# A change to a kernel

A Trainium2 kernel in Tile for eight cores. Each change is traced through the code before it is run; then its result is given, and at the end why.

## The inputs

From the reference program:

~~~python
D_MODEL = 1024
BATCH = 1
SEQ = 128
DEPTH = 1
DEC_BATCH = 1
DEC_SEQ = 1024
PAST_LEN = 128
GRID_W = 64
F_WIDTH = D_MODEL
F_GROUPS = 4
F_GROUP_W = F_WIDTH // F_GROUPS
D_INNER = 2 * D_MODEL
SSD_HEAD_DIM = 64
SSD_HEADS = D_INNER // SSD_HEAD_DIM
SSD_GROUPS = 8
D_STATE = 128
CONV_K = 3
CONV_DIM = D_INNER + 2 * SSD_GROUPS * D_STATE
CHUNK = 128
EPS = 1e-6
IN_WIDTH = 2 * F_WIDTH + D_INNER + CONV_DIM + 2 * SSD_HEADS + 2 * D_MODEL
kernel_name = "hybrid_fnet_ssd_prefix_diffusion_step"
_drawn_inputs = setup_float32
def setup_float32(seed: int = 0) -> dict:
    key = jax.random.key(0)
    ks = jax.random.split(key, 26)
    nrm = lambda k, shape, s: jax.random.normal(k, shape, jnp.float32) * s
    def dt_bias(k):
        u = jax.random.uniform(k, (DEPTH, SSD_HEADS), jnp.float32)
        dt0 = jnp.exp(u * (math.log(0.1) - math.log(0.001)) + math.log(0.001))
        return dt0 + jnp.log(-jnp.expm1(-dt0))
    st_shape = (DEC_BATCH, DEPTH, SSD_HEADS, SSD_HEAD_DIM, D_STATE)
    return {
        "x_prompt": nrm(ks[0], (BATCH, SEQ, D_MODEL), 1.0),
        "x_sample": nrm(ks[1], (DEC_BATCH, DEC_SEQ, D_MODEL), 1.0),
        "c": nrm(ks[2], (DEC_BATCH, D_MODEL), 1.0),
        "state_ssd_fwd": nrm(ks[3], st_shape, 0.05),
        "state_ssd_bwd": nrm(ks[4], st_shape, 0.05),
        "c_ctx": nrm(ks[5], (D_MODEL,), 1.0),
        "ada_w": nrm(ks[6], (DEPTH, D_MODEL, 3 * D_MODEL), 0.5 * D_MODEL ** -0.5),
        "ada_b": nrm(ks[7], (DEPTH, 3 * D_MODEL), 0.02),
        "pre_norm_w": 1.0 + nrm(ks[8], (DEPTH, D_MODEL), 0.1),
        "post_norm_w": 1.0 + nrm(ks[9], (DEPTH, D_MODEL), 0.1),
        "w_in": nrm(ks[10], (DEPTH, D_MODEL, IN_WIDTH), D_MODEL ** -0.5),
        "conv_w": nrm(ks[11], (DEPTH, CONV_K, CONV_DIM), CONV_K ** -0.5),
        "conv_b": nrm(ks[12], (DEPTH, CONV_DIM), 0.02),
        "dt_bias_fwd": dt_bias(ks[13]),
        "dt_bias_bwd": dt_bias(ks[14]),
        "a_log_fwd": jnp.log(jax.random.uniform(ks[15], (DEPTH, SSD_HEADS), jnp.float32, 1.0, 16.0)),
        "a_log_bwd": jnp.log(jax.random.uniform(ks[16], (DEPTH, SSD_HEADS), jnp.float32, 1.0, 16.0)),
        "d_skip": 1.0 + nrm(ks[17], (DEPTH, SSD_HEADS), 0.1),
        "ssd_norm_w": 1.0 + nrm(ks[18], (DEPTH, D_INNER), 0.1),
        "fnet_w": nrm(ks[19], (DEPTH, F_WIDTH, F_WIDTH), F_WIDTH ** -0.5),
        "w_branch_f": nrm(ks[20], (DEPTH, F_WIDTH, D_MODEL), F_WIDTH ** -0.5),
        "w_branch_s": nrm(ks[21], (DEPTH, D_INNER, D_MODEL), D_INNER ** -0.5),
        "w_out": nrm(ks[22], (DEPTH, D_MODEL, D_MODEL), D_MODEL ** -0.5),
    }
def setup_float32(seed=0):
    import zlib
    import numpy as np
    out = dict(_drawn_inputs(seed))
    spreads = {}
    factors = {}
    for name, (base, spread) in spreads.items():
        noise = np.random.default_rng([zlib.crc32(name.encode()), seed]).standard_normal(out[name].shape)
        drawn = base * np.exp(spread * noise) if base else spread * noise
        out[name] = __import__('jax').numpy.asarray(drawn.astype(out[name].dtype))
    for name, factor in factors.items():
        out[name] = (out[name] * factor).astype(out[name].dtype)
    return out
def setup_inputs():
    return {k: jnp.asarray(v).astype(jnp.bfloat16) for k, v in setup_float32(0).items()}
~~~

## The kernel

This version passes the check below. Lines that stand in the diff are not repeated here, as marked.

~~~python
import numpy as np
# ... lines 2 to 13 stand in the diff
    return np.ascontiguousarray(a).astype(ml_dtypes.bfloat16)
def _tables():
    i = np.arange(128)
    ident = np.eye(128)
    le = (i[:, None] <= i[None, :]).astype(np.float64)
    ge = (i[:, None] >= i[None, :]).astype(np.float64)
    gt = (i[:, None] > i[None, :]).astype(np.float64)
    lt = (i[:, None] < i[None, :]).astype(np.float64)
    ones = np.ones((128, 128))
    lp = 2 * np.pi * ((i[:, None] * i[None, :]) % 128) / 128
    np_ = 1.0 / np.sqrt(128 * 256)
    consts = np.stack([ident, le, ge, gt, lt, ones, np.cos(lp) * np_, -np.sin(lp) * np_], axis=1)
    w = np.arange(256)
    cs = np.zeros((2, 256, 129))
    for h in range(2):
        k = 64 * h + np.arange(64)
        th = 2 * np.pi * ((w[:, None] * k[None, :]) % 256) / 256
        cs[h, :, 0:64] = np.cos(th)
        cs[h, :, 64] = np.cos(2 * np.pi * ((w * (128 + 64 * h)) % 256) / 256)
        cs[h, :, 65:129] = np.sin(th)
    cs8 = np.stack([cs[g % 2] for g in range(8)])
    t, u = np.arange(1024), np.arange(576)
    th = 2 * np.pi * ((4 * (t // 64)[:, None] * (u // 64)[None, :] + (t % 64)[:, None] * (u % 64)[None, :]) % 64) / 64
    n = 1.0 / 512
    tab = np.stack([np.cos(th) * n, -np.sin(th) * n])
    return _bf(consts), _bf(cs8), _bf(tab)
def kernel(tc, ins, outs):
    nc = tc.nc
    v, a, g, pe, sy = nc.vector, nc.scalar, nc.gpsimd, nc.tensor, nc.sync
    consts_np, cs_np, tab_np = _tables()
    consts_d = nc.inline_tensor(consts_np, name="k_consts")
    cs_d = nc.inline_tensor(cs_np, name="k_cs")
    tab_d = nc.inline_tensor(tab_np, name="k_tab")
    pid = sy.partition_id()
    win = ins["w_in"][0].rearrange("(k p) n -> p k n", p=128)
    ncd = nc.allow_non_contiguous_dma(reason="narrow weight columns")
    with ncd, tc.sbuf_pool(name="sb", bufs=1) as sb, tc.psum_pool(name="ps", bufs=1) as ps:
        def T(shape, name, tag=None, dtype=BF, bufs=1):
            return sb.tile(list(shape), dtype, name=name, tag=tag or name, bufs=bufs)
        def mmt(dtype=F32, shape=(128, 512)):
            return ps.tile(list(shape), dtype, name="mm", tag="mm", bufs=3)
        def tpt(shape):
# ... lines 56 to 61 stand in the diff
        ones = cst[:, 5, :]
        hT = T([128, 8, 1152], "hT")
        ada_all = T([128, 8, 6], "ada_all", dtype=F32)
        s1 = T([128, 8, 2], "s1", dtype=F32)
        sh = T([128, 8, 2], "sh", dtype=F32)
        xT = T([128, 4, 1152], "xT")
        xsB = T([128, 9, 384], "xsB")
        sz = T([128, 9, 256], "sz")
        dt = T([128, 9, 8], "dt", dtype=F32)
        da = T([128, 9, 8], "da")
        ecs = T([128, 9, 8], "ecs", dtype=F32)
        cd = T([128, 9, 8], "cd", dtype=F32)
        wdec = T([128, 9, 8], "wdec", dtype=F32)
        nh = T([128, 16], "nh", dtype=F32)
        parf = T([128, 64], "parf", dtype=F32)
        v.memset(nh[:], -0.5)
        xall = T([128, 9, 1024], "xall", "A")
        xsrc = [ins["x_sample"][0, 128 * t:128 * t + 128, :] for t in range(8)] + [ins["x_prompt"][0]]
        cT = T([128, 8, 2], "cT")
        load(cT[:, :, 0], ins["c"][0].rearrange("(p a) -> p a", a=8))
        load(cT[:, :, 1], ins["c_ctx"].rearrange("(p a) -> p a", a=8))
        for t in range(2):
            load(xall[:, t, :], xsrc[t])
        adw = T([128, 8, 384], "adw", "T6")
        load(adw[:], ins["ada_w"][0].rearrange("(p a) n -> p a n", a=8)[:, :, bass.ds(pid * 384, 384)])
        load(cst[:, 0:1, :], consts_d[:, 0:1, :])
        adr = T([3, 128], "adr")
# ... lines 89 to 120 stand in the diff
        load(wdt[:, :, 0:4], win[:, :, bass.ds(pid * 4 + 8192, 4)])
        load(wdt[:, :, 4:8], win[:, :, bass.ds(pid * 4 + 8224, 4)])
        load(wx[:, :, 256:384], win[:, :, bass.ds(pid * 128 + 6144, 128)])
        load(wx[:, :, 0:256], win[:, :, bass.ds(pid * 256 + 4096, 256)])
        hrow = T([1, 20], "hrow")
        for o, n in ((0, "dt_bias_fwd"), (4, "dt_bias_bwd"), (8, "a_log_fwd"), (12, "a_log_bwd"), (16, "d_skip")):
            load(hrow[:, o:o + 4], ins[n][:, bass.ds(pid * 4, 4)])
        load(wx[:, :, 384:512], win[:, :, bass.ds(pid * 128 + 7168, 128)])
        load(prow[16:18, :], ins["ssd_norm_w"][0, bass.ds(pid * 256, 256)].rearrange("(b p) -> b p", p=128))
        cw, cb = ins["conv_w"][0], ins["conv_b"][0]
        for b in range(2):
            load(prow[18 + 3 * b:21 + 3 * b, :], cw[:, bass.ds(pid * 256 + 128 * b, 128)])
        load(prow[24:27, :], cw[:, bass.ds(pid * 128 + 2048, 128)])
        load(prow[27:30, :], cw[:, bass.ds(pid * 128 + 3072, 128)])
        load(prow[30:32, :], cb[bass.ds(pid * 256, 256)].rearrange("(b p) -> b p", p=128))
        load(prow[32:33, :], cb[bass.ds(pid * 128 + 2048, 128)].unsqueeze(0))
        load(prow[33:34, :], cb[bass.ds(pid * 128 + 3072, 128)].unsqueeze(0))
        wz = T([128, 8, 256], "wz", "T4")
        load(wz[:], win[:, :, bass.ds(pid * 256 + 2048, 256)])
        wu = T([128, 8, 256], "wu", "T4a")
        load(wu[:], win[:, :, bass.ds((pid // 2) * 256, 256)])
        cs = T([128, 2, 129], "cs")
        load(cs[:], cs_d[bass.ds(pid, 1), :, :].rearrange("o (b p) n -> p (o b) n", p=128))
# ... lines 144 to 185 stand in the diff
        dp = ps.tile([128, 9, 8], F32, name="sc", tag="sc", bufs=1)
        for t in range(9):
            for k in range(8):
                pe.matmul(dp[:, t, :], lhsT=hT[:, k, 128 * t:128 * t + 128], rhs=wdt[:, k, :], start=k == 0, stop=k == 7)
        dr = T([128, 9, 8], "dr", dtype=F32)
        v.tensor_tensor(out=dr[:], in0=dp[:], in1=parf[:, 34:42].unsqueeze(1).broadcast_to([128, 9, 8]), op=OP.add)
        nx = T([128, 9, 8], "nx", dtype=F32)
        v.scalar_tensor_tensor(out=nx[:], in0=dr[:], scalar=-1.0, in1=dr[:], op0=OP.mult, op1=OP.min)
        ex = T([128, 9, 8], "ex", dtype=F32)
        a.activation(ex[:], nx[:], ACT.Exp)
        ln = T([128, 9, 8], "ln", dtype=F32)
        a.activation(ln[:], ex[:], ACT.Ln, bias=1.0)
        v.scalar_tensor_tensor(out=dt[:], in0=dr[:], scalar=0.0, in1=ln[:], op0=OP.max, op1=OP.add)
# ... lines 199 to 206 stand in the diff
            pe.matmul(cp[:, j, :], lhsT=cst[:, lm, :], rhs=daf, start=True, stop=True)
        cpv = cp[:].rearrange("p j (c h) -> p j c h", h=8)
        edc = T([128, 9, 8], "edc", dtype=F32)
        a.activation(ecs[:, :, 0:4], cpv[:, 0, :, 0:4], ACT.Exp)
        a.activation(ecs[:, :, 4:8], cpv[:, 1, :, 4:8], ACT.Exp)
        a.activation(cd[:], cpv[:, 2], ACT.Exp)
        a.activation(edc[:, :, 0:4], cpv[:, 3, :, 0:4], ACT.Exp)
        a.activation(edc[:, :, 4:8], cpv[:, 4, :, 4:8], ACT.Exp)
        v.tensor_tensor(out=wdec[:], in0=edc[:], in1=dt[:], op=OP.mult)
# ... lines 216 to 252 stand in the diff
            for k in range(8):
                pe.transpose(tp[:, k, :], wu[:, k, 128 * b:128 * b + 128], ident)
            a.copy(wuT[:, b, :], tp[:].rearrange("p k n -> p (k n)"))
        WF = T([128, 8, 129], "WF")
        for k0, n in ((0, 3), (3, 3), (6, 2)):
            m = mmt()
            for k in range(k0, k0 + n):
                o = 129 * (k - k0)
                for b in range(2):
                    pe.matmul(m[:, o:o + 129], lhsT=wuT[:, b, 128 * k:128 * k + 128], rhs=cs[:, b, :], start=b == 0, stop=b == 1)
            v.tensor_copy(out=WF[:, k0:k0 + n, :], in_=m[:, 0:129 * n].rearrange("p (k n) -> p k n", k=n))
        for c in (8, 0, 7, 1, 6, 2, 5, 3, 4):
            tp = tpt((128, 3, 128))
            for b in range(3):
                pe.transpose(tp[:, b, :], xT[:, b, 128 * c:128 * c + 128], ident)
            a.copy(xsB[:, c, :], tp[:].rearrange("p b n -> p (b n)"))
        for t2 in (4, 0, 1, 2, 3):
            nt = 2 if t2 < 4 else 1
            m = mmt()
            for tt in range(nt):
                t = 2 * t2 + tt
                for k in range(8):
                    pe.matmul(m[:, 256 * tt:256 * tt + 256], lhsT=hT[:, k, 128 * t:128 * t + 128], rhs=wz[:, k, :], start=k == 0, stop=k == 7)
            a.activation(sz[:, 2 * t2:2 * t2 + nt, :].rearrange("p t n -> p (t n)"), m[:, 0:256 * nt], ACT.Silu)
        s0 = T([128, 2, 256], "s0")
        tp = tpt((128, 4, 128))
        for d in range(2):
            for b in range(2):
                pe.transpose(tp[:, 2 * d + b, :], st_in[:, d, b, :], ident)
        a.copy(s0[:].rearrange("p d n -> p (d n)"), tp[:].rearrange("p b n -> p (b n)"))
        CS = T([128, 2, 8, 256], "CS", "T8")
        stt = T([128, 4, 128], "stt", "st")
        def heads(ap):
            return ap.rearrange("p d (r q) -> p d r q", r=4)
        def bc64(ap):
            return ap.rearrange("p (d r) -> p d r", d=2).unsqueeze(3).broadcast_to([128, 2, 4, 64])
        for c in (8, 0, 7, 1, 6, 2, 5, 3, 4):
            xv = xsB[:, c, 0:256].rearrange("p (r q) -> p r q", r=4)
            xw = T([128, 2, 256], "xw", bufs=2)
            v.tensor_tensor(out=heads(xw[:]), in0=xv.unsqueeze(1).broadcast_to([128, 2, 4, 64]), in1=bc64(wdec[:, c, :]), op=OP.mult)
            st = ps.tile([128, 512], F32, name="yo", tag="yo", bufs=1)
            if c < 8:
                pe.matmul(st[:], lhsT=xsB[:, c, 256:384], rhs=xw[:].rearrange("p d n -> p (d n)"), start=True, stop=True)
                a.copy(CS[:, 0, c, :], st[:, 0:256])
                a.copy(CS[:, 1, 7 - c, :], st[:, 256:512])
            else:
                for d in range(2):
# ... lines 300 to 305 stand in the diff
        for j in range(7):
            prev = s0[:] if j == 0 else CS[:, :, j - 1, :]
            tm = T([128, 2, 256], "tm", bufs=1)
            v.tensor_tensor(out=heads(tm[:]), in0=heads(prev), in1=cdx[:, :, j, :].unsqueeze(3).broadcast_to([128, 2, 4, 64]), op=OP.mult)
            v.tensor_tensor(out=CS[:, :, j, :], in0=tm[:], in1=CS[:, :, j, :], op=OP.add)
        tab = T([128, 2, 8, 576], "tab", "A")
        for j in range(2):
            load(tab[:, j], tab_d[j].rearrange("(k p) n -> p k n", p=128))
        wg = T([128, 8, 384], "wg")
        for j, o in enumerate((1024, 8256, 9280)):
            load(wg[:, :, 128 * j:128 * j + 128], win[:, :, bass.ds(pid * 128 + o, 128)])
        fw = T([128, 8, 1024], "fw", "W", bufs=3)
        fsrc = ins["fnet_w"][0].rearrange("(q k) n -> k q n", k=256)
        fdst = fw[:].rearrange("p (q h) n -> p q h n", h=2)
        for h in range(2):
            load(fdst[0:64, :, h, :], fsrc[64 * h:64 * h + 64])
            load(fdst[64:65, :, h, :], fsrc[128 + 64 * h:129 + 64 * h])
            load(fdst[65:128, :, h, :], fsrc[193 - 64 * h:256 - 64 * h])
        def big(name, src, tag="W", bufs=3):
            w = T([128, 8, 1024], name, tag, bufs=bufs)
            load(w[:], src.rearrange("(k p) n -> p k n", p=128))
            return w
        wbf = big("wbf", ins["w_branch_f"][0])
        wbs0 = big("wbs0", ins["w_branch_s"][0, 0:1024, :])
        lA = T([128, 9, 128], "lA")
        lB = T([128, 9, 128], "lB")
        for t0 in (0, 3, 6):
            m = mmt()
            for t in range(t0, t0 + 3):
                o = 129 * (t - t0)
                for k in range(8):
                    pe.matmul(m[:, o:o + 129], lhsT=hT[:, k, 128 * t:128 * t + 128], rhs=WF[:, k, :], start=k == 0, stop=k == 7)
            mv = m[:, 0:387].rearrange("p (t n) -> p t n", t=3)
            ts_ = slice(t0, t0 + 3)
            a.copy(lA[:, ts_, 0:65], mv[:, :, 0:65])
            a.copy(lA[:, ts_, 65:128], mv[:, :, 63:0:-1])
            a.copy(lB[:, ts_, 0:64], mv[:, :, 65:129])
            a.activation(lB[:, ts_, 64:65], mv[:, :, 65:66], ACT.Copy, scale=-1.0)
            a.activation(lB[:, ts_, 65:128], mv[:, :, 128:65:-1], ACT.Copy, scale=-1.0)
        f_s = T([128, 8, 144], "f_s", "c1")
        f_r = T([128, 8, 144], "f_r", "c2")
        m = mmt()
        pe.matmul(m[:, 0:128], lhsT=lA[:, 8, :], rhs=cst[:, 6, :], start=True, stop=False)
        pe.matmul(m[:, 0:128], lhsT=lB[:, 8, :], rhs=cst[:, 7, :], start=False, stop=True)
        for t in range(8):
            pe.matmul(m[:, 128:192], lhsT=lA[:, t, :], rhs=tab[:, 0, t, 512:576], start=t == 0, stop=False)
            pe.matmul(m[:, 128:192], lhsT=lB[:, t, :], rhs=tab[:, 1, t, 512:576], start=False, stop=t == 7)
        a.copy(f_s[:, :, 128:144], m[:, 0:128].rearrange("p (s t) -> p s t", s=8))
        a.copy(f_s[:, 4, 0:64], m[:, 128:192])
        mq, mp = mmt(), mmt()
        for t in range(8):
            pe.matmul(mq[:], lhsT=lB[:, t, :], rhs=tab[:, 1, t, 0:512], start=t == 0, stop=t == 7)
        for t in range(8):
            pe.matmul(mp[:], lhsT=lA[:, t, :], rhs=tab[:, 0, t, 0:512], start=t == 0, stop=t == 7)
        q = T([128, 8, 64], "q", "T2", dtype=F32, bufs=4)
        a.copy(q[:].rearrange("p r c -> p (r c)"), mq[:])
        mpr = mp[:].rearrange("p (r c) -> p r c", c=64)
        v.tensor_tensor(out=f_s[:, 0:4, 0:128], in0=mp[:].rearrange("p (s t) -> p s t", s=4), in1=q[:].rearrange("p (s h) c -> p s (h c)", h=2), op=OP.add)
        for par, ro, hi in ((1, 64, 3), (2, 0, 4)):
            for co, ci in ((slice(1, 64), slice(63, 0, -1)), (slice(0, 1), slice(0, 1))):
                o = f_s[:, 7:hi:-1, ro + co.start:ro + co.stop]
                v.tensor_tensor(out=o, in0=mpr[:, par:8:2, ci], in1=q[:, par:8:2, ci], op=OP.subtract)
        with tc.collective(replica_groups=GROUPS, shared_outs=[f_r[:]], sems=1) as cc:
            inc = cc.remote_dma_broadcast_einops(f_r[:], f_s[:], remote_sem=cc.sems[0], rearrange="R p S c -> S p R c")
            cc.wait_inc(cc.sems[0], inc, acquire=[f_r[:]])
        wbs1 = big("wbs1", ins["w_branch_s"][0, 1024:2048, :], "A", 1)
        g_s = T([128, 8, 3, 144], "g_s", "T6")
        g_r = T([128, 8, 3, 144], "g_r")
        def gate_unit(j):
            for lo, n in ((0, 512), (512, 512), (1024, 128)):
                m = mmt()
                for k in range(8):
                    pe.matmul(m[:, 0:n], lhsT=wg[:, k, 128 * j:128 * j + 128], rhs=hT[:, k, lo:lo + n], start=k == 0, stop=k == 7)
                if lo < 1024:
                    dst = g_s[:, lo // 128:lo // 128 + 4, j, 0:128]
                    s_ = 4
                else:
                    dst = g_s[:, :, j, 128:144]
                    s_ = 8
                mv = m[:, 0:n].rearrange("p (s t) -> p s t", s=s_)
                a.activation(dst, mv, ACT.Silu if j == 0 else ACT.Tanh, scale=1.0 if j == 0 else 0.5)
        def gate_exchange():
# ... lines 388 to 398 stand in the diff
            xdt = T([128, 2, 256], "xdt", bufs=3)
            g.tensor_tensor(out=heads(xdt[:]), in0=xv.unsqueeze(1).broadcast_to([128, 2, 4, 64]), in1=bc64(dt[:, c, :]), op=OP.mult)
            xsD = T([128, 256], "xsD", bufs=2)
            g.tensor_tensor(out=xsD[:].rearrange("p (r q) -> p r q", r=4), in0=xv, in1=parf[:, 50:54].unsqueeze(2).broadcast_to([128, 4, 64]), op=OP.mult)
            scp = ps.tile([128, 128], F32, name="sc", tag="sc", bufs=1)
            pe.matmul(scp[:], lhsT=xT[:, 2, cs_], rhs=xT[:, 3, cs_], start=True, stop=True)
            SF = T([128, 2, 128], "SF", bufs=2)
            v.tensor_tensor(out=SF[:], in0=scp[:].unsqueeze(1).broadcast_to([128, 2, 128]), in1=masks, op=OP.mult)
            G = T([128, 2, 4, 128], "G", "raw", bufs=2)
            v.tensor_tensor(out=G[:], in0=SF[:].unsqueeze(2).broadcast_to([128, 2, 4, 128]), in1=E[:, c].unsqueeze(1).broadcast_to([128, 2, 4, 128]), op=OP.mult)
            yp = ps.tile([128, 256], F32, name="y", tag="y", bufs=1)
            pe.matmul(yp[:], lhsT=ident, rhs=xsD[:], start=True, stop=False)
            for d in range(2):
                for r in range(4):
                    pe.matmul(yp[:, 64 * r:64 * r + 64], lhsT=G[:, d, r, :], rhs=xdt[:, d, 64 * r:64 * r + 64], start=False, stop=(c == 8 and d == 1 and r == 3))
            if c < 8:
                yo = ps.tile([128, 512], F32, name="yo", tag="yo", bufs=1)
                pe.matmul(yo[:, 0:256], lhsT=xT[:, 3, cs_], rhs=s0[:, 0, :] if c == 0 else CS[:, 0, c - 1, :], start=True, stop=True)
                pe.matmul(yo[:, 256:512], lhsT=xT[:, 3, cs_], rhs=s0[:, 1, :] if c == 7 else CS[:, 1, 6 - c, :], start=True, stop=True)
                ty = T([128, 2, 256], "ty", bufs=2)
                v.tensor_tensor(out=ty[:].rearrange("p d (r q) -> p (d r) q", r=4), in0=yo[:].rearrange("p (h q) -> p h q", h=8),
                                in1=ecs[:, c, :].unsqueeze(2).broadcast_to([128, 8, 64]), op=OP.mult)
                pe.matmul(yp[:], lhsT=ident, rhs=ty[:, 0, :], start=False, stop=False)
                pe.matmul(yp[:], lhsT=ident, rhs=ty[:, 1, :], start=False, stop=True)
            yz = T([128, 256], "yz", bufs=2)
            v.tensor_tensor(out=yz[:], in0=yp[:], in1=sz[:, c, :], op=OP.mult)
            yj = T([128, 256], "yj", bufs=1)
            a.activation(yj[:], yz[:], ACT.Square, accum_out=yss[:, c:c + 1])
            v.tensor_scalar(out=yms[:, c:c + 1], in0=yss[:, c:c + 1], scalar1=1.0 / 256, scalar2=EPS, op0=OP.mult, op1=OP.add)
            g.tensor_tensor(out=yrs[:, c:c + 1], in0=yms[:, c:c + 1], in1=nh[:, 0:1], op=OP.pow)
            yn = T([128, 256], "yn", bufs=2)
            v.tensor_scalar(out=yn[:], in0=yz[:], scalar1=yrs[:, c:c + 1], scalar2=None, op0=OP.mult)
            tp = tpt((128, 2, 128))
            for b in range(2):
                pe.transpose(tp[:, b, :], yn[:, 128 * b:128 * b + 128], ident)
            for b in range(2):
                if c < 8:
                    a.activation(y_s[:, c, b, 0:128], tp[:, b, :], ACT.Copy, scale=parf[:, 16 + b:17 + b])
                else:
# ... lines 438 to 450 stand in the diff
        for c_ in range(2):
            for hf in range(2):
                m = mmt()
# ... lines 454 to 477 stand in the diff
        load(pown[:], ins["x_prompt"][0, bass.ds(pid * 16, 16), :])
        y_r = T([128, 8, 2, 144], "y_r", "T4")
        with tc.collective(replica_groups=GROUPS, shared_outs=[y_r[:]], sems=1) as cc:
            inc = cc.remote_dma_broadcast_einops(y_r[:].rearrange("p r j c -> p r (j c)"), y_s[:].rearrange("p r j c -> p r (j c)"), remote_sem=cc.sems[0], rearrange="R p S c -> S p R c")
            cc.wait_inc(cc.sems[0], inc, acquire=[y_r[:]])
        def ev_s(n0, cnt, m):
            t_ = T([128, 3, 144], "mst", "T1", bufs=2)
            v.scalar_tensor_tensor(out=t_[:, 0:cnt, :], in0=g_r[:, n0:n0 + cnt, 2, :], scalar=1.0, in1=m, op0=OP.add, op1=OP.mult)
            v.tensor_tensor(out=mt[:, n0:n0 + cnt, :], in0=t_[:, 0:cnt, :], in1=mf[:, n0:n0 + cnt, :], op=OP.add)
        proj(lambda k: (wbs0 if k < 8 else wbs1)[:, k % 8], [y_r[:, k // 2, k % 2, :] for k in range(16)], ev_s)
        osb = T([128, 1024], "osb", "T2", bufs=4)
        psb = T([16, 1024], "psb", "lB")
        oss = T([128, 8], "oss", dtype=F32)
        for P, lo, xres, res, c_, o in ((128, 0, xown, osb, 0, 0), (16, 128, pown, psb, 1, 4)):
            ms_ = []
# ... lines 493 to 499 stand in the diff
            v.tensor_tensor(out=oss[0:P, o + 2:o + 3], in0=oss[0:P, o:o + 1], in1=oss[0:P, o + 1:o + 2], op=OP.add)
            v.tensor_scalar(out=oss[0:P, o + 2:o + 3], in0=oss[0:P, o + 2:o + 3], scalar1=1.0 / 1024, scalar2=4 * EPS, op0=OP.mult, op1=OP.add)
            g.tensor_tensor(out=oss[0:P, o + 3:o + 4], in0=oss[0:P, o + 2:o + 3], in1=nh[0:P, 0:1], op=OP.pow)
            for hf in range(2):
                sl_ = slice(512 * hf, 512 * hf + 512)
# ... lines 505 to 516 stand in the diff
~~~

## The check

Each version is built for the chip and then run in the instruction-level simulator with its race detector on. The run must end, and the outputs must be finite and agree with the reference within bounds. A version can fail by a data race, a semaphore race, a deadlock, NaN or inf, wrong values, a read of memory that it has not written, or a refusal by the build. The simulator fills memory that was never written with NaN and refuses most reads of bytes that still belong to an earlier tile. Tile gives a tile its slot at its first write; tiles of one tag take their slots in the order in which the code first writes them, while other ready work may be reordered; a deadlock over slots is found when the kernel is built.

## Change 1, to the kernel above

~~~diff
--- before.py
+++ after.py
@@ -2,12 +2,14 @@
 import ml_dtypes
 import concourse.bass as bass
 from concourse import mybir
+from concourse.libnrt import PhysicalAddress, get_dma_mask_from_physical, logical_to_physical_core_id
 F32 = mybir.dt.float32
 BF = mybir.dt.bfloat16
 ACT = mybir.ActivationFunctionType
 OP = mybir.AluOpType
 GROUPS = [list(range(8))]
 EPS = 1e-6
+ENG = mybir.EngineType
 def input_shard_spec():
     return {}
 def _bf(a):
@@ -56,6 +58,21 @@
             return ps.tile(list(shape), BF, name="tp", tag="tp", bufs=1)
         def load(t, src):
             sy.dma_start(out=t, in_=src)
+        def gather0(bufs, pieces):
+            with tc.collective(replica_groups=GROUPS, shared_outs=bufs, sems=1, alternate_barrier_sems=True) as cc:
+                for arm in tc.SwitchCoreId([ENG.Pool], n=256):
+                    rank = arm.logical % 8
+                    base = arm.logical - rank
+                    phys = [logical_to_physical_core_id(base + r, arm.node_id_4, trn_type="TRN2") for r in range(8)]
+                    masks_ = [get_dma_mask_from_physical(p, phys[0]) for p in phys]
+                    if rank:
+                        pa = PhysicalAddress.from_phys(phys[0])
+                        for dst, src in pieces:
+                            cc.remote_dma(dst(rank), src, remote_sem=cc.sems[0], pid=pa.pnc, routing_id=pa.rid, dma_engine_mask=masks_[rank])
+                    else:
+                        cc.wait_entry_barrier(synchronizes=bufs)
+                        total = len(pieces) * sum(bin(m_).count("1") for m_ in masks_[1:])
+                        cc.wait_inc(cc.sems[0], total, acquire=bufs)
         cst = T([128, 8, 128], "cst")
         ident = cst[:, 0, :]
         masks = cst[:, 1:3, :]
@@ -89,32 +106,91 @@
         load(adr[:], ins["ada_b"][0, bass.ds(pid * 384, 384)].rearrange("(j p) -> j p", p=128))
         for t in range(2, 5):
             load(xall[:, t, :], xsrc[t])
-        th = T([128, 16], "th", dtype=F32)
-        cf = cT[:].rearrange("p a c -> p (a c)")
-        a.activation(th[:], cf, ACT.Tanh, scale=0.5)
-        sc_c = T([128, 8, 2], "sc_c")
-        t1 = T([128, 16], "t1", dtype=F32)
-        v.scalar_tensor_tensor(out=t1[:], in0=th[:], scalar=1.0, in1=cf, op0=OP.add, op1=OP.mult)
-        v.tensor_scalar(out=sc_c[:].rearrange("p a c -> p (a c)"), in0=t1[:], scalar1=0.5, scalar2=None, op0=OP.mult)
-        tp = tpt((128, 4))
-        pe.transpose(tp[:, 0:3], adr[:], ident[0:3, 0:3])
-        adb = T([128, 3], "adb", dtype=F32)
-        v.tensor_copy(out=adb[:], in_=tp[:, 0:3])
-        ap_ = mmt()
-        for j in range(3):
-            for k in range(8):
-                pe.matmul(ap_[:, 2 * j:2 * j + 2], lhsT=adw[:, k, 128 * j:128 * j + 128], rhs=sc_c[:, k, :], start=k == 0, stop=k == 7)
-        ada = T([128, 3, 2], "ada", dtype=F32)
-        v.tensor_tensor(out=ada[:], in0=ap_[:, 0:6].rearrange("p (j c) -> p j c", j=3), in1=adb[:].unsqueeze(2).broadcast_to([128, 3, 2]), op=OP.add)
-        with tc.collective(replica_groups=GROUPS, shared_outs=[ada_all[:]], sems=1) as cc:
-            inc = cc.remote_dma_broadcast_einops(ada_all[:], ada[:].rearrange("p j c -> p (j c)"), remote_sem=cc.sems[0], repeat="R p f -> S p R f")
-            cc.wait_inc(cc.sems[0], inc, acquire=[ada_all[:]])
-        v.tensor_copy(out=xall[:, 5:9, 0:1].rearrange("p t o -> p (t o)"), in_=ada[:].rearrange("p j c -> p (j c)")[:, 0:4])
         prow = T([34, 128], "prow")
         load(prow[0:8, :], ins["pre_norm_w"][0].rearrange("(k p) -> k p", p=128))
         load(prow[8:16, :], ins["post_norm_w"][0].rearrange("(k p) -> k p", p=128))
-        for t in range(5, 9):
-            load(xall[:, t, :], xsrc[t])
+        ss = T([128, 9], "ss", dtype=F32)
+        rs = T([128, 9], "rs", dtype=F32)
+        ms = T([128, 9], "ms", dtype=F32)
+        dg = T([128, 9, 128], "dg", "lA")
+        def stat(t):
+            jk = T([128, 1024], "jk", "T2", bufs=4)
+            if t % 2 == 0:
+                a.activation(jk[:], xall[:, t, :], ACT.Square, accum_out=ss[:, t:t + 1])
+            else:
+                v.tensor_tensor_reduce(out=jk[:], in0=xall[:, t, :], in1=xall[:, t, :], scale=1.0, scalar=0.0, op0=OP.mult, op1=OP.add, accum_out=ss[:, t:t + 1])
+        def rstd(t0, t1_):
+            sl_ = slice(t0, t1_)
+            v.tensor_scalar(out=ms[:, sl_], in0=ss[:, sl_], scalar1=1.0 / 1024, scalar2=EPS, op0=OP.mult, op1=OP.add)
+            g.tensor_tensor(out=rs[:, sl_], in0=ms[:, sl_], in1=nh[:, 0:t1_ - t0], op=OP.pow)
+        def diag(t0, t1_):
+            for t in range(t0, t1_):
+                v.tensor_scalar(out=dg[:, t, :], in0=ident, scalar1=rs[:, t:t + 1], scalar2=None, op0=OP.mult)
+        def xpose(k, t0, t1_, cnd):
+            m = mmt()
+            for t in range(t0, t1_):
+                pe.matmul(m[:, 128 * (t - t0):128 * (t - t0) + 128], lhsT=xall[:, t, 128 * k:128 * k + 128], rhs=dg[:, t, :], start=True, stop=True)
+            o = hT[:, k, 128 * t0:128 * t1_]
+            i_ = m[:, 0:128 * (t1_ - t0)]
+            if k % 2 == 0:
+                a.activation(o, i_, ACT.Identity, scale=s1[:, k, cnd:cnd + 1], bias=sh[:, k, cnd:cnd + 1])
+            else:
+                v.tensor_scalar(out=o, in0=i_, scalar1=s1[:, k, cnd:cnd + 1], scalar2=sh[:, k, cnd:cnd + 1], op0=OP.mult, op1=OP.add)
+        with tc.manual_schedule(engines={ENG.DVE, ENG.Activation, ENG.PE}):
+            th = T([128, 16], "th", dtype=F32)
+            cf = cT[:].rearrange("p a c -> p (a c)")
+            a.activation(th[:], cf, ACT.Tanh, scale=0.5)
+            sc_c = T([128, 8, 2], "sc_c")
+            t1 = T([128, 16], "t1", dtype=F32)
+            v.scalar_tensor_tensor(out=t1[:], in0=th[:], scalar=1.0, in1=cf, op0=OP.add, op1=OP.mult)
+            v.tensor_scalar(out=sc_c[:].rearrange("p a c -> p (a c)"), in0=t1[:], scalar1=0.5, scalar2=None, op0=OP.mult)
+            stat(0)
+            stat(1)
+            ap_ = mmt()
+            for j in range(3):
+                for k in range(8):
+                    pe.matmul(ap_[:, 2 * j:2 * j + 2], lhsT=adw[:, k, 128 * j:128 * j + 128], rhs=sc_c[:, k, :], start=k == 0, stop=k == 7)
+            tp = tpt((128, 4))
+            pe.transpose(tp[:, 0:3], adr[:], ident[0:3, 0:3])
+            adb = T([128, 3], "adb", dtype=F32)
+            v.tensor_copy(out=adb[:], in_=tp[:, 0:3])
+            ada = T([128, 3, 2], "ada", dtype=F32)
+            v.tensor_tensor(out=ada[:], in0=ap_[:, 0:6].rearrange("p (j c) -> p j c", j=3), in1=adb[:].unsqueeze(2).broadcast_to([128, 3, 2]), op=OP.add)
+            with tc.collective(replica_groups=GROUPS, shared_outs=[ada_all[:]], sems=1) as cc:
+                inc = cc.remote_dma_broadcast_einops(ada_all[:], ada[:].rearrange("p j c -> p (j c)"), remote_sem=cc.sems[0], repeat="R p f -> S p R f")
+                cc.wait_inc(cc.sems[0], inc, acquire=[ada_all[:]])
+            v.tensor_copy(out=xall[:, 5:9, 0:1].rearrange("p t o -> p (t o)"), in_=ada[:].rearrange("p j c -> p (j c)")[:, 0:4])
+            for t in range(5, 9):
+                load(xall[:, t, :], xsrc[t])
+            rstd(0, 2)
+            stat(2)
+            stat(3)
+            diag(0, 2)
+            rstd(2, 4)
+            tp = tpt((128, 16))
+            pe.transpose(tp[:, 0:16], prow[0:16, :], ident[0:16, 0:16])
+            v.tensor_copy(out=parf[:, 0:16], in_=tp[:, 0:16])
+            adv = ada_all[:].rearrange("p r (j c) -> p (r j) c", c=2)
+            v.tensor_copy(out=sh[:], in_=adv[:, 0:8, :])
+            v.scalar_tensor_tensor(out=s1[:], in0=adv[:, 8:16, :], scalar=1.0, in1=parf[:, 0:8].unsqueeze(2).broadcast_to([128, 8, 2]), op0=OP.add, op1=OP.mult)
+            diag(2, 4)
+            stat(4)
+            for k in range(8):
+                xpose(k, 0, 4, 0)
+                if k == 3:
+                    stat(5)
+                    stat(6)
+                    rstd(4, 6)
+                if k == 5:
+                    diag(4, 6)
+                    stat(7)
+                    stat(8)
+                    rstd(6, 9)
+            diag(6, 9)
+            for k in range(8):
+                xpose(k, 4, 8, 0)
+            for k in range(8):
+                xpose(k, 8, 9, 1)
         load(cst[:, 1:8, :], consts_d[:, 1:8, :])
         wdt = T([128, 8, 8], "wdt")
         wx = T([128, 8, 512], "wx", "T8")
@@ -144,42 +220,10 @@
         st_in = T([128, 2, 2, 128], "st_in", "st")
         for d, n in enumerate(("state_ssd_fwd", "state_ssd_bwd")):
             load(st_in[:, d], ins[n][0, 0].rearrange("h p n -> (h p) n")[bass.ds(pid * 256, 256), :].rearrange("(b p) n -> p b n", p=128))
-        ss = T([128, 9], "ss", dtype=F32)
-        rs = T([128, 9], "rs", dtype=F32)
-        ms = T([128, 9], "ms", dtype=F32)
-        dg = T([128, 9, 128], "dg", "lA")
-        for t0, t1_ in ((0, 2), (2, 4), (4, 6), (6, 9)):
-            for t in range(t0, t1_):
-                jk = T([128, 1024], "jk", "T2", bufs=4)
-                if t % 2 == 0:
-                    a.activation(jk[:], xall[:, t, :], ACT.Square, accum_out=ss[:, t:t + 1])
-                else:
-                    v.tensor_tensor_reduce(out=jk[:], in0=xall[:, t, :], in1=xall[:, t, :], scale=1.0, scalar=0.0, op0=OP.mult, op1=OP.add, accum_out=ss[:, t:t + 1])
-            sl_ = slice(t0, t1_)
-            v.tensor_scalar(out=ms[:, sl_], in0=ss[:, sl_], scalar1=1.0 / 1024, scalar2=EPS, op0=OP.mult, op1=OP.add)
-            g.tensor_tensor(out=rs[:, sl_], in0=ms[:, sl_], in1=nh[:, 0:t1_ - t0], op=OP.pow)
-            for t in range(t0, t1_):
-                v.tensor_scalar(out=dg[:, t, :], in0=ident, scalar1=rs[:, t:t + 1], scalar2=None, op0=OP.mult)
-        tp = tpt((128, 16))
-        pe.transpose(tp[:, 0:16], prow[0:16, :], ident[0:16, 0:16])
-        v.tensor_copy(out=parf[:, 0:16], in_=tp[:, 0:16])
-        adv = ada_all[:].rearrange("p r (j c) -> p (r j) c", c=2)
-        v.tensor_copy(out=sh[:], in_=adv[:, 0:8, :])
-        v.scalar_tensor_tensor(out=s1[:], in0=adv[:, 8:16, :], scalar=1.0, in1=parf[:, 0:8].unsqueeze(2).broadcast_to([128, 8, 2]), op0=OP.add, op1=OP.mult)
-        for t0, t1_, cnd in ((0, 4, 0), (4, 8, 0), (8, 9, 1)):
-            for k in range(8):
-                m = mmt()
-                for t in range(t0, t1_):
-                    pe.matmul(m[:, 128 * (t - t0):128 * (t - t0) + 128], lhsT=xall[:, t, 128 * k:128 * k + 128], rhs=dg[:, t, :], start=True, stop=True)
-                o = hT[:, k, 128 * t0:128 * t1_]
-                i_ = m[:, 0:128 * (t1_ - t0)]
-                if k % 2 == 0:
-                    a.activation(o, i_, ACT.Identity, scale=s1[:, k, cnd:cnd + 1], bias=sh[:, k, cnd:cnd + 1])
-                else:
-                    v.tensor_scalar(out=o, in0=i_, scalar1=s1[:, k, cnd:cnd + 1], scalar2=sh[:, k, cnd:cnd + 1], op0=OP.mult, op1=OP.add)
         tp = tpt((128, 34))
         pe.transpose(tp[:, 0:34], prow[0:34, :], ident[0:34, 0:34])
-        v.tensor_copy(out=parf[:, 16:34], in_=tp[:, 16:34])
+        v.tensor_copy(out=parf[:, 16:18], in_=tp[:, 16:18])
+        v.tensor_scalar(out=parf[:, 18:34], in0=tp[:, 18:34], scalar1=0.5, scalar2=None, op0=OP.mult)
         m = ps.tile([128, 512], F32, name="sc", tag="sc", bufs=1)
         pe.matmul(m[:, 0:20], lhsT=ones[0:1, :], rhs=hrow[:], start=True, stop=True)
         v.tensor_copy(out=parf[:, 34:54], in_=m[:, 0:20])
@@ -199,8 +243,6 @@
         ea = T([128, 8], "ea", dtype=F32)
         a.activation(ea[:], parf[:, 42:50], ACT.Exp)
         v.scalar_tensor_tensor(out=da[:], in0=dt[:], scalar=-1.0, in1=ea[:].unsqueeze(1).broadcast_to([128, 9, 8]), op0=OP.mult, op1=OP.mult)
-        daf32 = T([128, 9, 8], "daf32", dtype=F32)
-        v.tensor_copy(out=daf32[:], in_=da[:])
         cp = ps.tile([128, 5, 72], F32, name="sc", tag="sc", bufs=1)
         daf = da[:].rearrange("p c h -> p (c h)")
         for j, lm in enumerate((1, 2, 5, 3, 4)):
@@ -216,37 +258,42 @@
         E = T([128, 9, 4, 128], "E")
         for i, c in enumerate((8, 0, 7, 1, 6, 2, 5, 3, 4)):
             rh = T([128, 2, 4, 128], "rh", "T2", bufs=4)
-            if i % 3 == 1:
-                g.tensor_tensor(out=rh[:], in0=masks.unsqueeze(2).broadcast_to([128, 2, 4, 128]),
-                                in1=da[:, c, :].rearrange("p (d r) -> p d r", d=2).unsqueeze(3).broadcast_to([128, 2, 4, 128]), op=OP.mult)
-            else:
-                for d in range(2):
-                    for r in range(4):
-                        v.tensor_scalar(out=rh[:, d, r, :], in0=masks[:, d, :], scalar1=daf32[:, c, 4 * d + r:4 * d + r + 1], scalar2=None, op0=OP.mult)
+            (v if i % 3 == 0 else g).tensor_tensor(
+                out=rh[:], in0=masks.unsqueeze(2).broadcast_to([128, 2, 4, 128]),
+                in1=da[:, c, :].rearrange("p (d r) -> p d r", d=2).unsqueeze(3).broadcast_to([128, 2, 4, 128]), op=OP.mult)
             sg = ps.tile([128, 512], F32, name="sg", tag="sg", bufs=1)
             pe.matmul(sg[:], lhsT=cst[:, 3, :], rhs=rh[:, 0].rearrange("p r l -> p (r l)"), start=True, stop=False)
             pe.matmul(sg[:], lhsT=cst[:, 4, :], rhs=rh[:, 1].rearrange("p r l -> p (r l)"), start=False, stop=True)
             a.activation(E[:, c].rearrange("p r l -> p (r l)"), sg[:], ACT.Exp)
         wcols = ((18, 19, 20), (21, 22, 23), (24, 25, 26), (27, 28, 29))
-        for blk in (2, 0, 1, 3):
-            raw = T([128, 1156], "raw", bufs=2)
-            v.memset(raw[:, 0:1], 0.0)
-            v.memset(raw[:, 1025:1027], 0.0)
-            v.memset(raw[:, 1155:1156], 0.0)
-            for lo, n, o in ((0, 512, 1), (512, 512, 513), (1024, 128, 1027)):
-                m = mmt()
-                for k in range(8):
-                    pe.matmul(m[:, 0:n], lhsT=wx[:, k, 128 * blk:128 * blk + 128], rhs=hT[:, k, lo:lo + n], start=k == 0, stop=k == 7)
-                a.copy(raw[:, o:o + n], m[:, 0:n])
+        raws = {}
+        segs = ((0, 512, 1), (512, 512, 513), (1024, 128, 1027))
+        for blk, sg_ in ((2, 0), (0, 0), (2, 1), (2, 2), (0, 1), (0, 2), (1, 0), (1, 1), (1, 2), (3, 0), (3, 1), (3, 2)):
+            if sg_ == 0:
+                raw = T([128, 1156], "raw", bufs=2)
+                v.memset(raw[:, 0:1], 0.0)
+                v.memset(raw[:, 1025:1027], 0.0)
+                v.memset(raw[:, 1155:1156], 0.0)
+                raws[blk] = raw
+            raw = raws[blk]
+            lo, n, o = segs[sg_]
+            m = mmt()
+            for k in range(8):
+                pe.matmul(m[:, 0:n], lhsT=wx[:, k, 128 * blk:128 * blk + 128], rhs=hT[:, k, lo:lo + n], start=k == 0, stop=k == 7)
+            a.copy(raw[:, o:o + n], m[:, 0:n])
+            if sg_ < 2:
+                continue
             w0, w1, w2 = wcols[blk]
             c1 = T([128, 1154], "c1")
-            v.tensor_scalar(out=c1[:], in0=raw[:, 0:1154], scalar1=parf[:, w0:w0 + 1], scalar2=None, op0=OP.mult)
+            v.tensor_scalar(out=c1[:], in0=raw[:, 0:1154], scalar1=parf[:, w0:w0 + 1], scalar2=parf[:, 30 + blk:31 + blk], op0=OP.mult, op1=OP.add)
             c2 = T([128, 1154], "c2")
             v.scalar_tensor_tensor(out=c2[:], in0=raw[:, 1:1155], scalar=parf[:, w1:w1 + 1], in1=c1[:], op0=OP.mult, op1=OP.add)
             c3 = T([128, 1154], "c3")
             v.scalar_tensor_tensor(out=c3[:], in0=raw[:, 2:1156], scalar=parf[:, w2:w2 + 1], in1=c2[:], op0=OP.mult, op1=OP.add)
-            a.activation(xT[:, blk, 0:1024], c3[:, 0:1024], ACT.Silu, bias=parf[:, 30 + blk:31 + blk])
-            a.activation(xT[:, blk, 1024:1152], c3[:, 1026:1154], ACT.Silu, bias=parf[:, 30 + blk:31 + blk])
+            ct = T([128, 1154], "ct", "c1")
+            a.activation(ct[:], c3[:], ACT.Tanh)
+            for p0, q0, n in ((0, 0, 1024), (1026, 1024, 128)):
+                v.scalar_tensor_tensor(out=xT[:, blk, q0:q0 + n], in0=ct[:, p0:p0 + n], scalar=1.0, in1=c3[:, p0:p0 + n], op0=OP.add, op1=OP.mult)
         wuT = T([128, 2, 1024], "wuT", "T4b")
         for b in range(2):
             tp = tpt((128, 8, 128))
@@ -300,6 +347,14 @@
                     for b in range(2):
                         pe.matmul(st[:, 256 * d + 128 * b:256 * d + 128 * b + 128], lhsT=xw[:, d, 128 * b:128 * b + 128], rhs=xsB[:, c, 256:384], start=True, stop=True)
                 a.copy(stt[:].rearrange("p b n -> p (b n)"), st[:])
+        sd = nc.dram_tensor("s_gather", [8, 128, 512], BF)
+        gather0([sd[:, :, :]], [(lambda r: sd[r], stt[:].rearrange("p b n -> p (b n)"))])
+        with tc.If(pid == 0):
+            for d in range(2):
+                for b in range(2):
+                    so = outs[2 + d][0, 0].rearrange("(R b r) p n -> b R (r p) n", R=8, b=2)[b]
+                    sy.dma_start(out=so[0], in_=stt[:, 2 * d + b, :])
+                    sy.dma_start(out=so[1:8], in_=sd[1:8, :, 128 * (2 * d + b):128 * (2 * d + b) + 128])
         cdx = T([128, 2, 8, 4], "cdx", dtype=F32)
         v.tensor_copy(out=cdx[:, 0], in_=cd[:, 0:8, 0:4])
         v.tensor_copy(out=cdx[:, 1], in_=cd[:, 7::-1, 4:8])
@@ -388,11 +443,32 @@
             with tc.collective(replica_groups=GROUPS, shared_outs=[g_r[:]], sems=1) as cc:
                 inc = cc.remote_dma_broadcast_einops(g_r[:].rearrange("p r j c -> p r (j c)"), g_s[:].rearrange("p r j c -> p r (j c)"), remote_sem=cc.sems[0], rearrange="R p S c -> S p R c")
                 cc.wait_inc(cc.sems[0], inc, acquire=[g_r[:]])
+        NB = ((0, 3), (3, 3), (6, 2))
+        def proj(ws, rhs, evac):
+            nk = len(rhs)
+            for n0, cnt in NB:
+                m = mmt()
+                for i in range(cnt):
+                    n = n0 + i
+                    for k in range(nk):
+                        pe.matmul(m[:, 144 * i:144 * i + 144], lhsT=ws(k)[:, 128 * n:128 * n + 128], rhs=rhs[k], start=k == 0, stop=k == nk - 1)
+                evac(n0, cnt, m[:, 0:144 * cnt].rearrange("p (n t) -> p n t", n=cnt))
+        f1 = T([128, 8, 144], "f1", "c3")
+        mf = T([128, 8, 144], "mf", "c1")
+        mt = T([128, 8, 144], "mt", "c3")
+        wref = {}
+        def fnet_unit():
+            proj(lambda k: fw[:, k], [f_r[:, k, :] for k in range(8)],
+                 lambda n0, cnt, m: v.tensor_tensor(out=f1[:, n0:n0 + cnt, :], in0=m, in1=g_r[:, n0:n0 + cnt, 0, :], op=OP.mult))
+            wref["wo"] = big("wo", ins["w_out"][0])
+        def branch_unit():
+            proj(lambda k: wbf[:, k], [f1[:, k, :] for k in range(8)],
+                 lambda n0, cnt, m: v.scalar_tensor_tensor(out=mf[:, n0:n0 + cnt, :], in0=g_r[:, n0:n0 + cnt, 1, :], scalar=1.0, in1=m, op0=OP.add, op1=OP.mult))
         y_s = T([128, 8, 2, 144], "y_s", "T4a")
         yss = T([128, 9], "yss", dtype=F32)
         yms = T([128, 9], "yms", dtype=F32)
         yrs = T([128, 9], "yrs", dtype=F32)
-        units = {3: lambda: gate_unit(0), 4: lambda: gate_unit(1), 2: lambda: gate_unit(2), 5: gate_exchange}
+        units = {3: lambda: gate_unit(0), 4: lambda: gate_unit(1), 2: lambda: gate_unit(2), 5: gate_exchange, 1: fnet_unit, 6: branch_unit}
         for c in (8, 3, 4, 2, 5, 1, 6, 0, 7):
             cs_ = slice(128 * c, 128 * c + 128)
             xv = xsB[:, c, 0:256].rearrange("p (r q) -> p r q", r=4)
@@ -438,13 +514,6 @@
                     a.activation(y_s[:, :, b, 128:144], tp[:, b, :].rearrange("p (s t) -> p s t", s=8), ACT.Copy, scale=parf[:, 16 + b:17 + b])
             if c in units:
                 units[c]()
-        sd = nc.dram_tensor("s_gather", [8, 128, 512], BF)
-        with tc.collective(replica_groups=GROUPS, shared_outs=[sd[:, :, :]], sems=1) as cc:
-            inc = cc.remote_dma_broadcast_einops(sd[:, :, :], stt[:].rearrange("p b n -> p (b n)"), remote_sem=cc.sems[0], repeat="R p f -> S R p f")
-            cc.wait_inc(cc.sems[0], inc, acquire=[sd[:, :, :]])
-        for d in range(2):
-            for b in range(2):
-                sy.dma_start(out=outs[2 + d][0, 0].rearrange("(R b r) p n -> b R (r p) n", R=8, b=2)[b], in_=sd[:, :, 128 * (2 * d + b):128 * (2 * d + b) + 128])
         gpT = T([128, 8, 2], "gpT")
         v.tensor_tensor(out=gpT[:], in0=adv[:, 16:24, :], in1=parf[:, 8:16].unsqueeze(2).broadcast_to([128, 8, 2]), op=OP.mult)
         gp = T([128, 2, 1024], "gp", "T4b")
@@ -454,24 +523,6 @@
                 for k in range(4):
                     pe.matmul(m[:, 128 * k:128 * k + 128], lhsT=gpT[:, 4 * hf + k, c_:c_ + 1].broadcast_to([128, 128]), rhs=ident, start=True, stop=True)
                 a.copy(gp[:, c_, 512 * hf:512 * hf + 512], m[:])
-        NB = ((0, 3), (3, 3), (6, 2))
-        def proj(ws, rhs, evac):
-            nk = len(rhs)
-            for n0, cnt in NB:
-                m = mmt()
-                for i in range(cnt):
-                    n = n0 + i
-                    for k in range(nk):
-                        pe.matmul(m[:, 144 * i:144 * i + 144], lhsT=ws(k)[:, 128 * n:128 * n + 128], rhs=rhs[k], start=k == 0, stop=k == nk - 1)
-                evac(n0, cnt, m[:, 0:144 * cnt].rearrange("p (n t) -> p n t", n=cnt))
-        f1 = T([128, 8, 144], "f1", "c3")
-        mf = T([128, 8, 144], "mf", "c1")
-        mt = T([128, 8, 144], "mt", "c3")
-        proj(lambda k: fw[:, k], [f_r[:, k, :] for k in range(8)],
-             lambda n0, cnt, m: v.tensor_tensor(out=f1[:, n0:n0 + cnt, :], in0=m, in1=g_r[:, n0:n0 + cnt, 0, :], op=OP.mult))
-        wo = big("wo", ins["w_out"][0])
-        proj(lambda k: wbf[:, k], [f1[:, k, :] for k in range(8)],
-             lambda n0, cnt, m: v.scalar_tensor_tensor(out=mf[:, n0:n0 + cnt, :], in0=g_r[:, n0:n0 + cnt, 1, :], scalar=1.0, in1=m, op0=OP.add, op1=OP.mult))
         xown = T([128, 1024], "xown", "WF")
         pown = T([16, 1024], "pown")
         load(xown[:], ins["x_sample"][0, bass.ds(pid * 128, 128), :])
@@ -493,7 +544,7 @@
             for hf in range(2):
                 m = mmt()
                 for k in range(8):
-                    pe.matmul(m[0:P, :], lhsT=mt[:, k, lo:lo + P], rhs=wo[:, k, 512 * hf:512 * hf + 512], start=k == 0, stop=k == 7)
+                    pe.matmul(m[0:P, :], lhsT=mt[:, k, lo:lo + P], rhs=wref["wo"][:, k, 512 * hf:512 * hf + 512], start=k == 0, stop=k == 7)
                 oj = T([128, 512], "oj", "T2", bufs=4)
                 a.activation(oj[0:P, :], m[0:P, :], ACT.Square, accum_out=oss[0:P, o + hf:o + hf + 1])
                 ms_.append(m)
@@ -505,12 +556,12 @@
                 t_ = T([128, 512], "ot", "T1", bufs=2)
                 v.scalar_tensor_tensor(out=t_[0:P, :], in0=ms_[hf][0:P, :], scalar=oss[0:P, o + 3:o + 4], in1=gp[0:P, c_, sl_], op0=OP.mult, op1=OP.mult)
                 v.tensor_tensor(out=res[:, sl_], in0=t_[0:P, :], in1=xres[:, sl_], op=OP.add)
-        od = nc.dram_tensor("o_gather", [8, 128, 1024], BF)
-        pd = nc.dram_tensor("p_gather", [8, 16, 1024], BF)
-        with tc.collective(replica_groups=GROUPS, shared_outs=[od[:, :, :], pd[:, :, :]], sems=2) as cc:
-            inc = cc.remote_dma_broadcast_einops(od[:, :, :], osb[:], remote_sem=cc.sems[0], repeat="R p f -> S R p f")
-            inc2 = cc.remote_dma_broadcast_einops(pd[:, :, :], psb[:], remote_sem=cc.sems[1], repeat="R p f -> S R p f")
-            cc.wait_inc(cc.sems[0], inc, acquire=[od[:, :, :]])
-            cc.wait_inc(cc.sems[1], inc2, acquire=[pd[:, :, :]])
-        sy.dma_start(out=outs[1][0].rearrange("(r p) n -> r p n", r=8), in_=od[:, :, :])
-        sy.dma_start(out=outs[0][0].rearrange("(r p) n -> r p n", r=8), in_=pd[:, :, :])
+        ob = T([128, 8, 1024], "ob", "hT")
+        pb = T([128, 1024], "pb", "T2", bufs=4)
+        gather0([ob[:], pb[:]], [(lambda r: ob[:, r, :], osb[:]), (lambda r: pb[16 * r:16 * r + 16, :], psb[:])])
+        oo = outs[1][0].rearrange("(r p) n -> p r n", r=8)
+        with tc.If(pid == 0):
+            sy.dma_start(out=oo[:, 0, :], in_=osb[:])
+            sy.dma_start(out=outs[0][0, 0:16, :], in_=psb[:])
+            sy.dma_start(out=oo[:, 1:8, :], in_=ob[:, 1:8, :])
+            sy.dma_start(out=outs[0][0, 16:128, :], in_=pb[16:128, :])
~~~

### Trace

1. Hunks in order.
 - Imports: `PhysicalAddress`, two core-id helpers, `ENG`.
 - `gather0`: a collective with one semaphore and a Pool switch over core ids. Ranks 1 to 7 send to rank 0, and rank 0 waits.
 - Prologue: statistics, `dg`, `hT` and the ada exchange move into `tc.manual_schedule` over DVE, Activation and PE. Tags T2, lA, mm and tp.
 - `parf[:, 18:34]` is halved; `daf32` goes; `rh` is one op on DVE or Pool.
 - Convolution segments are interleaved over two `raw` slots; bias moves into `c1`; Silu becomes Tanh in `ct` (tag c1).
 - State gather moves up: `sd` in DRAM, stores under `tc.If(pid == 0)`.
 - `proj`, `f1`, `mf`, `mt` move up; `fnet_unit` runs at c=1 and `branch_unit` at c=6. `wo` becomes `wref["wo"]`.
 - Tail: `ob` (tag hT), `pb` (tag T2), `gather0`, stores on core 0.

2. Can the fixed order in the prologue lock? DVE runs t1, sc_c, stat(1), the `adb` copy, `ada`, the `xall[:, 5:9, 0:1]` copy, rstd(0,2), stat(3), diag(0,2), rstd(2,4), the `parf` copy, `sh`, `s1`, diag(2,4), then odd xpose evacuations. ACT runs th, stat(0), stat(2), stat(4), then even ones. For rstd(6,9), DVE needs stat(8), which ACT runs after k=4 and before k=6. DVE also needs loads 5 to 8, which wait for the earlier DVE copy into `xall`. Each wait points backwards in the written order, so no cycle arises.

3. Slots in that block. `jk` uses T2 with four slots: jk(4) takes jk(0)'s, whose writer is its only user. `tp` has one slot: (128,4) is released by the `adb` copy, before (128,16). `mm` has three: `ap_` is released at `ada`; xpose k=3 needs k=0's slot, evacuated on ACT with `s1` already queued earlier on DVE. The last, (8,9) at k=7, is the same. Closed.

4. Do the statistics read written data? `xall` 0 to 4 are loaded above the block, and 5 to 8 inside it before stat(5) at k==3. The prow transpose reads rows 0:16, both loaded just above; rows 16:34 come later and are read by the (128,34) transpose. `ident` is `cst[:, 0]`, loaded early; `cst[:, 1:8]` still arrives before masks and `ones` are read. `rs[:, 0:2]` is written by Pool pow before diag(0,2). `dg` is read by xpose only after its diag. Closed.

5. Pool holds the ada exchange and the pows. Does a pow caught behind the exchange block a peer? What each core sends is `ada`, which needs only `sc_c`, `adw`, `adr` and ident, no pow. All cores therefore send, and the exchange ends.

6. Convolution arithmetic. With halved taps and bias, c3 = x/2, and `(tanh(c3) + 1) * c3` = x·sigmoid(x), equal to Silu. Column 30+blk holds prow row 30+blk: 30 and 31 for the inner channels, 32 for B, 33 for C, matching blk 0 to 3. The norm weights at 16:18 stay unhalved, as `parf[:, 16 + b:17 + b]` needs. The two copied pieces, 0:1024 and 1026:1154, match the old indices. Rounding tanh to bf16 costs about 0.002·|c3| to 0.004·|c3|, about the size of other bf16 roundings here.

7. `raw` order: blk 2, blk 0, blk 1, blk 3. When blk 1 writes, blk 2's three taps are already written, at (2,2). Blk 3 takes blk 0's slot after (0,2). The c1 tag: c1's last reader is the c2 op; `ct` follows; the next c1 waits for the two `xT` ops reading `ct`. All earlier in the code. `c1`'s scalar2 is fp32, like scalar1. Columns 0, 1025, 1026 and 1155 are memset, so the reads of 1156 columns are all written. Closed.

8. `rh`: both engines get SBUF bf16 operands with free shape [2,4,128]. Pool touches no PSUM. The form is the one the old Pool branch had, with the same masks·da product, and `daf32` has no other user in the printed lines. Closed.

9. `gather0` counts. Rank 0 waits for `len(pieces) * sum(popcount(masks_[1:]))`, and each rank r issues len(pieces) transfers with `masks_[r]`. If each engine posts one, the sum matches exactly, and two pieces on one semaphore are safe because only the full total is awaited. The Trainium skill warns that only a full count proves landing, which this meets. How `remote_dma` increments under a mask is not printed.

10. Can a peer write `sd`, `ob` or `pb` too early? `shared_outs=bufs` names them; rank 0, which sends nothing, calls `wait_entry_barrier(synchronizes=bufs)`. Could a fast sender's next barrier mix with a slow core's gather barrier, since senders do not wait for data? `alternate_barrier_sems=True` puts the barrier on other semaphores. The next exchange, f, is all-to-all, so every core has sent in it before the alternate set returns at the tail. No mix is visible.

11. State store. `sd[1:8]` is written by ranks 1 to 7 and read after the wait; row 0 comes from `stt` locally. Shapes: `so[0]` is [128,128] against `stt[:, j, :]`; `so[1:8]` is [7,128,128] against the `sd` slice. Core 0's sync queue may stall here before loading `tab`. Do the others need core 0's `tab` to send `stt`? No: `stt` is computed from `xw` and `xsB` at c==8, not from `tab`, so the stall ends.

12. Moved units. Chunk order 8,3,4,2,5,1,6,0,7: gates at 3,4,2, exchange at 5, fnet at 1, branch at 6. `f_r` and `g_r` are thus issued before their reads. `wo` is the fourth W tile over three slots and takes `fw`'s, whose reads end in `fnet_unit` just above the load. `f1` takes c3 and `mt` takes it after `branch_unit`; `mf` takes c1 after `f_s` is sent. `wref["wo"]` is set before the tail. Does another core's missing `f_r` hold this one for ever? The f exchange precedes it on every core.

13. Tail. `ob` is 16384 bytes against `hT` at 18432; `hT`'s last readers are the gate matmuls, long issued. `pb` is 2048 bytes, T2's existing size. T2 writes run oj, oj, osb, oj, oj, pb: osb holds one slot, and pb takes a retired one. Reads are `ob[:, 1:8]` and `pb[16:128]`, exactly what ranks 1 to 7 write; rank 0's pieces come from `osb` and `psb`. No unwritten byte is read.

14. Only core 0 now writes outputs; whether the check compares other cores' outputs is not printed. The condition uses `pid` from the sync engine, and only sync instructions stand inside.

15. Weighing: no ordering, slot, count or arithmetic fault was found. The riskiest new access is the remote write into `ob` in `hT`'s slot, closed by `shared_outs=bufs` and the summed wait. Residual doubt lies in the outputs of cores other than 0 and unseen collective internals. The forecast is a pass.

Verdict before the run: it passes the check (chance of passing: 72 in 100).

### Result

The version passed the check.

## Why change 1 passed

A near version failed with a semaphore race:

~~~text
concourse.bass_interp.WorkerRaceCondition: Worker process crashed during simulation: 1 (exit code 1)
[cut]
~~~

From that version to this one:

~~~diff
--- before.py
+++ after.py
@@ -60,5 +60,5 @@
             sy.dma_start(out=t, in_=src)
         def gather0(bufs, pieces):
-            with tc.collective(replica_groups=GROUPS, shared_outs=bufs, sems=1) as cc:
+            with tc.collective(replica_groups=GROUPS, shared_outs=bufs, sems=1, alternate_barrier_sems=True) as cc:
                 for arm in tc.SwitchCoreId([ENG.Pool], n=256):
                     rank = arm.logical % 8
~~~

The easiest place to break is the barrier inside `gather0`. In the older exchanges every core both sends and receives data from all eight. In `gather0` ranks 1 to 7 only send, and only rank 0 has `cc.wait_entry_barrier(synchronizes=bufs)` and an awaited count. A sender therefore gets no data back that would show how far the others have come before it enters the next collective and signals there.

The line that keeps this right is `with tc.collective(replica_groups=GROUPS, shared_outs=bufs, sems=1, alternate_barrier_sems=True) as cc:`. The near version differs only by lacking `alternate_barrier_sems=True`, and it failed with a semaphore race (`WorkerRaceCondition`). The printed message is cut and names no pair. The likely pair is a barrier signal from a neighbouring collective, such as the f exchange after the state gather, against a barrier wait of `gather0` or the reverse. The race detector reports a remote increment that a wait did not count when it is ordered neither after that wait nor after the increments that the wait counted. With the flag the gathers' barrier signals go, as its name says, to other semaphores. The two gathers have the all-to-all f, g and y exchanges between them.

The rule comes from the code, the one-line difference and what the detector reports.

On a chip. No chip run of this version is shown, and a pass in the simulator leaves that open.

The trace in hindsight. The forecast was right, and step 10 decided it: it asked whether "a fast sender's next barrier mix with a slow core's gather barrier" and closed on `alternate_barrier_sems=True`, the line the near run isolates.

Step 11 holds: `wait_inc` itself holds no engine, but the store that reads `sd[1:8]` stands on core 0's sync queue and waits there for the count.

Step 13 holds too: its order "oj, oj, osb, oj, oj, pb" is the order of first writes under T2, since `psb` uses the tag lB.

Step 9 rested on unprinted increments per mask, and step 14 on unprinted check rules; the pass settles both for the simulator.

To carry over. When an all-to-all exchange becomes a gather to one core, check whether senders can reach a neighbouring collective's barrier early, and whether its signals share semaphores with the gather's barrier.
